# A change to a kernel

A Trainium2 kernel in raw Bass. Each change is traced through the code before it is run; then its result is given, and at the end why.

## The inputs

From the reference program:

~~~python
D_MODEL = 1024
BATCH = 1
SEQ = 512
DEPTH = 1
HEAD_DIM = 64
N_HEADS = 8
N_KV_HEADS = 2
GROUP = N_HEADS // N_KV_HEADS
WINDOW = 128
BLOCK = 128
ATTN_SCALE = HEAD_DIM ** -0.5
ATTN_WIDTH = N_HEADS * HEAD_DIM
KV_WIDTH = N_KV_HEADS * HEAD_DIM
CONV_GROUPS = 8
CONV_WIDTH = CONV_GROUPS * 64
CONV_K = 3
IN_WIDTH = ATTN_WIDTH + 2 * KV_WIDTH + 3 * CONV_WIDTH + 2 * D_MODEL
D_FF = 2816
FFN_CONV_K = 3
NORM_EPS = 1e-5
DEPTH_2 = 2
CHUNK = 64
MIX_WIDTH = D_MODEL
ATT_HEADS = 8
ATT_HEAD_DIM = 64
ATT_WIDTH = ATT_HEADS * ATT_HEAD_DIM
LEFT_CHUNKS = 8
BAND = (LEFT_CHUNKS + 1) * CHUNK
REL_CLIP = 256
RET_HEADS = 4
RET_HEAD_DIM = 128
RET_WIDTH = RET_HEADS * RET_HEAD_DIM
SPLIT_WIDTHS = (ATT_WIDTH, ATT_WIDTH, ATT_WIDTH, ATT_WIDTH,
                RET_WIDTH, RET_WIDTH, RET_WIDTH, RET_WIDTH)
IN_WIDTH_2 = sum(SPLIT_WIDTHS)
EPS = 1e-6
ROPE_BASE = 10000.0
NEG_INF = -1e30
_drawn_inputs = setup_inputs
def setup_inputs(seed=0):
    out = dict(first_inputs(seed))
    for name, value in second_inputs(seed + 1).items():
        if name != "x":
            out[name + "_2"] = value
    return out
def setup_inputs(seed=0):
    import zlib
    import numpy as np
    out = dict(_drawn_inputs(seed))
    spreads = {}
    factors = {'sinks': 7.599, 'ffn_norm': 2.922, 'rel_bias_2': 8.0, 'final_gain_2': 2.867}
    for name, (base, spread) in spreads.items():
        noise = np.random.default_rng([zlib.crc32(name.encode()), seed]).standard_normal(out[name].shape)
        drawn = base * np.exp(spread * noise) if base else spread * noise
        out[name] = __import__('jax').numpy.asarray(drawn.astype(out[name].dtype))
    for name, factor in factors.items():
        out[name] = (out[name] * factor).astype(out[name].dtype)
    return out
~~~

## The kernel

This version passes the check below. Parts that the changes do not touch are left out, as marked.

~~~python
from contextlib import ExitStack
import numpy as np
import concourse.bass as bass
from concourse import mybir
ACT = mybir.ActivationFunctionType
ALU = mybir.AluOpType
F32 = mybir.dt.float32
F32R = mybir.dt.float32r
I32 = mybir.dt.int32
AX = mybir.AxisListType
MASKED = -1e30
WARM = 10
ROUND = float(1.5 * 2 ** 23)
WH, WL, Z = 0, 3072, 6144
XH, XL = Z, Z + 4096
# ... lines 16 to 27 left out
XBH, XBL = Z + 22528, Z + 26624
# ... lines 29 to 52 left out
SLOTS = ["q1", "k1", "g0", "g1", "q2", "k2", "v4", "v5", "g2", "q3", "k3", "g3", "q4", "k4", "v6",
         "v7", "q5", "k5", "g4", "q6", "k6", "q7", "k7", "g5", "g6", "g7"]
POOL_LOW = {f"{l}{u}" for l in range(2) for u in ("q0", "v7", "k5", "q6", "q7", "k7", "g5", "g6", "g7")}
def tall(w, c0, nk=8, k0=0):
    return [(w, [(128 * (k0 + k), 128)], c0, 128) for k in range(nk)]
# ... lines 58 to 126 left out
class Queues:
# ... lines 128 to 131 left out
    def put(self, engine, name, after, fn, sem=None, step=1):
        if name is not None:
# ... lines 134 to 139 left out
        self.q[engine].append((name, [self.at[w] for w in after], fn, sem, step))
    def A(self, name, after, fn):
        self.put("scalar", name, after, fn)
    def V(self, name, after, fn):
        self.put("vector", name, after, fn)
    def G(self, name, after, fn):
        self.put("gpsimd", name, after, fn)
    def T(self, name, after, fn):
        self.put("tensor", name, after, fn)
    def dma(self, name, after, out, src, sem, engine="sync"):
        self.put(engine, name, after, lambda e: e.dma_start(out, src), sem=sem, step=16)
    def emit(self, engine, e, sems):
        waited = {}
        for name, waits, fn, sem, step in self.q[engine]:
# ... lines 154 to 157 left out
            inst = fn(e)
            if name is not None:
                inst.then_inc(sems[sem], step)
def two_blocks_kernel(nc, w_units, consts, dmat, x, x_rows, pvec, positions, rel, gain, out, stop=None):
# ... lines 162 to 164 left out
    index = {k: i for i, k in enumerate(keys)}
    NU = len(keys)
    ctx = ExitStack()
    with ctx:
# ... lines 169 to 173 left out
        A, V, G, T, dma = Q.A, Q.V, Q.G, Q.T, Q.dma
        def R(c, n=512, p0=0, p1=128):
            return RA[p0:p1, c:c + n]
        def Rf(c, n=512, p0=0, p1=128):
            return RA[p0:p1, c:c + n].bitcast(F32)
        def F(c, n=512, p0=0, p1=128):
            return FA[p0:p1, c:c + n]
# ... lines 181 to 186 left out
        def bank(b, n=512, c=0, p0=0, p1=128):
# ... lines 188 to 194 left out
        def copy(dst, src):
            return lambda eng: eng.activation(dst, src, ACT.Copy)
        def func(dst, src, f, scale=1.0, bias=0.0, accum=None):
            if accum is None:
                return lambda eng: eng.activation(dst, src, f, bias=bias, scale=scale)
            return lambda eng: eng.activation(dst, src, f, bias=bias, scale=scale, accum_out=accum)
# ... lines 201 to 210 left out
        def ts(dst, src, s1, op0, s2=None, op1=None):
            if s2 is None:
# ... lines 213 to 223 left out
        def free(x, *names):
            held.discard(x)
            freed[x] = list(names)
        def in_step(chains):
            chains = [c for c in chains if c is not None]
            while chains:
                chains = [c for c in chains if next(c, 0) is None]
        def staggered(chains):
            chains = list(chains)
            for n in range(len(chains) + 1):
                if n < len(chains):
                    next(chains[n], 0)
                if n:
                    in_step([chains[n - 1]])
        later = []
        def catch_up(n):
            in_step([later.pop(0)() for _ in range(min(n, len(later)))])
        midway = []
        def at_half():
            jobs = midway[:]
            del midway[:]
            for job in jobs:
                job()
        issued = [0]
        prepared = [0]
        w_slot = {u: (WH + 1024 * (u % 3), WL + 1024 * (u % 3)) for u in range(NU)}
        f3 = index["f3"]
        for n in range(4):
            w_slot[f3 + n] = (XH + 2048 * n, XH + 2048 * n + 1024)
        w_slot[f3 + 4] = (QK, QK + 1024)
        def load_to(u):
            while issued[0] <= min(u, NU - 1):
                v = issued[0]
                n = widths[v]
                dma(f"raw.{v}", [f"wl.{v - 3}"] if v >= 3 else [], F(RAW + 1024 * (v % 3), n),
                    w_units[v][:, 0:n], f"raw{v % 3}")
                issued[0] += 1
        def prepare_to(u):
            while prepared[0] <= min(u, NU - 1):
                v = prepared[0]
                load_to(v)
                n = widths[v]
                h, l = w_slot[v]
                wait = [f"raw.{v}"]
                if 3 <= v < f3:
                    wait.append(f"gemm.{keys[v - 3]}")
                if v == f3:
                    wait.append("gemm.1g7")
                if v == f3 + 4:
                    wait.append("1s.10.1")
                A(f"wh.{v}", wait, copy(R(h, n), F(RAW + 1024 * (v % 3), n)))
# ... lines 275 to 290 stand in the diff
                if xafter is not None:
                    after = after + xafter(k)
                mm3(bank(b), R(h + 128 * k, 128), R(l + 128 * k, 128), R(xh(k)), R(xl(k)),
                    k == 0, k == nk - 1, after, f"gemm.{key}" if k == nk - 1 else None)
                if k == nk // 2 - 1:
                    at_half()
        def gemm_pair(keys_, banks, xh, xl, nk=8, xafter=None):
            us = [unit(keys_[0]), index[keys_[1]]]
            for k in range(nk):
                for key, u, b in zip(keys_, us, banks):
                    h, l = w_slot[u]
                    after = [f"wl.{u}"] + take(f"bank{b}") if k == 0 else []
                    if xafter is not None:
                        after = after + xafter(k)
                    mm3(bank(b), R(h + 128 * k, 128), R(l + 128 * k, 128), R(xh(k)), R(xl(k)),
                        k == 0, k == nk - 1, after, f"gemm.{key}" if k == nk - 1 else None)
                at_half()
        def gemm_wide(key, ks, banks, xh, xl, first, last, xafter):
            u = unit(key)
            h, l = w_slot[u]
            for i, k in enumerate(ks):
                for m, b in enumerate(banks):
                    after = xafter(k)
                    if m == 0 and (i == 0 or u == 1):
                        after = after + [f"wl.{u}.{i}" if u == 1 else f"wl.{u}"]
                    if first and i == 0:
                        after = after + take(f"bank{b}")
                    c = 512 * i + 128 * m
                    fin = i == 1 and m == len(banks) - 1
                    mm3(bank(b), R(h + c, 128), R(l + c, 128), R(xh(k)), R(xl(k)),
                        first and i == 0, last and i == 1, after, f"gemm.{key}" if fin else None)
                if i == 0:
                    at_half()
        def gemm_first(key, banks, xh, xl):
            h, l = w_slot[0]
            for i in range(2):
                halves = ((h, xh, [f"xh.{i}", f"wh.0.{i}"]), (h, xl, [f"xl.{i}"]), (l, xh, [f"wl.0.{i}"]))
                for n, (w, xop, after) in enumerate(halves):
                    for m, b in enumerate(banks):
                        fin = f"gemm.{key}" if i == 1 and n == 2 and m == 3 else None
                        T(fin, after if m == 0 else [], mmul(bank(b), R(w + 512 * i + 128 * m, 128), R(xop(i)),
                                                             i == 0 and n == 0, False))
        def token_major(key, ks, places, colw, first, last, xafter=None, high=XH, low=XL):
            u = unit(key)
            hw, lw = w_slot[u]
            n = 0
            for i, k in enumerate(ks):
                for t in range(4):
                    b, c = places[t]
# ... lines 340 to 342 left out
                    if xafter is not None:
                        after = after + xafter(k)
# ... lines 345 to 374 left out
        def col_rstd(tag, ms, dst, tmp, after, n=4):
# ... lines 376 to 380 left out
        def bit_rstd(tag, ss, ms, dst, tmp, after, scale, eps, E=G):
            if ss is not None:
# ... lines 383 to 389 left out
            for n in range(3):
                last = tag if n == 2 else f"{tag}.y{n}"
                E(f"{tag}.t{n}", [prev], mul(t, F(ms, 4), y))
                if E is V:
# ... lines 394 to 459 left out
        for t in range(2):
            load_rows(t)
        HB, NSINK, SS, MS, RC, TMP = columns(16), columns(8), columns(4), columns(4), columns(4), columns(4)
        zero("z1a", K2A, 512, [])
        zero("z1", K2B, 512, [])
        V("one", [], lambda e: e.memset(F(TMP, 4), 1.0))
        A("table", ["one"], func(F(RC, 4), F(TMP, 4), ACT.Exp))
        xh = lambda k: XH + 512 * k
        xl = lambda k: XL + 512 * k
        x0h = lambda k: X0H + 512 * k
        x0l = lambda k: X0L + 512 * k
        for n in range(WARM):
            T(None, ["z1a"] if n == 0 else [], mmul(bank(7), R(K2A, 128), R(K2A), True, True))
        def first_operand(k):
            gain = F(PV + PV_G1 + k, 1)
            A(f"xh.{k}", [f"x.{k}", "pvec"], func(R(x0h(k)), F(H + 512 * k), ACT.Copy, scale=gain))
            V(f"xl.{k}", [f"xh.{k}"], stt(R(x0l(k)), F(H + 512 * k), gain, Rf(x0h(k)), ALU.mult, ALU.subtract))
        def square_rows(t):
            A(f"ss.{t}", [f"rows.{t}"], func(F(XIN + 1024 * t, 1024), F(XIN + 1024 * t, 1024), ACT.Square, accum=F(SS + t, 1)))
        for v in range(2):
            for i in range(2):
                c = 1024 * v + 512 * i
                first_operand(2 * v + i)
                A(f"wh.{v}.{i}", [f"raw.{v}.{i}"], copy(R(WH + c), F(RAW + c)))
                V(f"wl.{v}.{i}", [f"wh.{v}.{i}"], sub(R(WL + c), F(RAW + c), Rf(WH + c)))
            Q.at[f"wl.{v}"] = Q.at[f"wl.{v}.1"]
            if v == 0:
                load_to(3)
                for t in range(2, 4):
                    load_rows(t)
        prepared[0] = 2
        first_operand(4)
        first_operand(5)
        prepare_to(2)
        first_operand(6)
        first_operand(7)
        V("nsink", ["pvec"], ts(F(NSINK, 8), F(PV + PV_SINK, 8), -1.0, ALU.mult))
        V("hb", ["pvec"], ts(F(HB, 16), F(PV + PV_BIN + 18, 16), 0.5, ALU.mult))
        def stacked_q(key, b, qa, qb, after, bias=None, scale=1.0, src=None):
            of = (lambda p: bank(b, 512, 0, p, p + 64)) if src is None else (lambda p: F(src[0], 512, p, p + 64))
            for n, (q, p) in enumerate(((qa, 0), (qb, 64))):
                f = ACT.Copy if bias is None else ACT.Identity
                bb = 0.0 if bias is None else F(bias, 1, p, p + 64)
                A(f"{key}.h{n}", after, func(R(q, 512, p, p + 64), of(p), f, scale=scale, bias=bb))
            yield
            for n, (q, p) in enumerate(((qa, 0), (qb, 64))):
                dst, hi = R(q, 512, 64 - p, 128 - p), Rf(q, 512, p, p + 64)
                if bias is None:
# ... lines 508 to 524 stand in the diff
                if bias is None:
# ... lines 526 to 533 stand in the diff
        def stacked_v(key, b, dst, after):
            src = bank(b).rearrange("p (h d) -> p h d", h=8)
            d = lambda c: steps(R(dst + c, 64), [[128, 8], [1, 64]])
            return src, d(0), d(64)
        def normalise(tag, k, gain_col, ready, read, engine=V):
            t, tn = t_slot()
            V(f"{tag}.f{k}", [ready] + take(tn), stt(F(t), F(H + 512 * k), F(gain_col + k, 1), F(RB), ALU.mult, ALU.mult))
            A(f"{tag}.h{k}", [f"{tag}.f{k}", read], copy(R(xh(k)), F(t)))
            yield
            engine(f"{tag}.l{k}", [f"{tag}.h{k}"], sub(R(xl(k)), F(t), Rf(xh(k))))
            free(tn, f"{tag}.l{k}")
        NORMALISED = ([], [0, 1], [2, 3], [4, 5, 6, 7])
        qb = [1, 2, 3, 4]
        bin_ = PV + PV_BIN
        def spread_rstd():
            spread("rb", RC, 0, ["rc"])
            A("rn", ["rb"], copy(F(RB), bank(0)))
            free("bank0", "rn")
        def normal(k):
            return normalise("x0", k, PV + PV_G1, "rn", "rn", G if k in (1, 3, 5) else V)
        def scaled(key, b, dst, room):
            V(f"{key}.n", [f"gemm.{key}", "rn"] + room, mul(F(dst), bank(b), F(RB)))
            free(f"bank{b}", f"{key}.n")
        def q_scale(m):
            V(f"qn.{m}", ["gemm.q.w3", "rn", "ss.3"], mul(F(QT + 512 * m), bank(qb[m]), F(RB)))
            free(f"bank{qb[m]}", f"qn.{m}")
        def q_split(m):
            yield from stacked_q(f"q{m}", qb[m], QA + 512 * m, QB + 512 * m, [f"qn.{m}"], bin_ + m, src=(QT + 512 * m, f"qt{m}"))
        def k_evacuate():
            t, tn = t_slot()
            scaled("k", 5, t, take(tn))
            yield from stacked_k("k", 5, K1A, K1B, K2A, K2B, ["k.n"], "z1", bin_ + 4, src=(t, tn))
        def v_evacuate():
            t, tn = t_slot()
            scaled("v", 6, t, take(tn))
            A("vf", ["v.n"], func(F(VF), F(t), ACT.Identity, bias=F(bin_ + 5, 1)))
            free(tn, "vf")
            yield
        def early_gate(w, m, b, c, col):
            gemm_tall(f"{w}{m}", b, x0h, x0l)
            def evacuate():
                scaled(f"{w}{m}", b, c, [])
                yield
                A(f"{w}t.{m}", [f"{w}{m}.n"], func(F(c), F(c), ACT.Tanh, scale=0.5, bias=F(HB + col + m, 1)))
            return evacuate()
        gemm_first("q.w0", qb, x0h, x0l)
        square_rows(0)
        square_rows(1)
        prepare_to(3)
        square_rows(2)
        square_rows(3)
        bit_rstd("rc", SS, MS, RC, TMP, ["ss.3"], 1.0 / 1024, 1e-5, V)
        for g in range(1, 4):
            if g == 3:
                midway.append(spread_rstd)
            gemm_wide(f"q.w{g}", [2 * g, 2 * g + 1], qb, x0h, x0l, False, g == 3, lambda k: [f"xl.{k}"])
        dma("mask", ["ss.3"], F(MASK, 256), consts[1:3].rearrange("a p q -> p a q"), "c2")
        staggered([normal(0)])
        gemm_tall("k", 5, x0h, x0l)
        for m in range(4):
            q_scale(m)
        staggered([q_split(0), normal(1), q_split(1)])
        gemm_tall("v", 6, x0h, x0l)
        staggered([k_evacuate(), normal(2), q_split(2)])
        gate = early_gate("ga", 0, 1, TG0, 0)
        staggered([v_evacuate(), normal(3), q_split(3), gate])
        gate = early_gate("gc", 0, 2, TG0 + 512, 8)
        staggered([normal(4), gate, normal(5)])
        gate = early_gate("ga", 1, 3, TG1, 0)
        staggered([normal(6), gate, normal(7)])
        gate = early_gate("gc", 1, 4, TG1 + 512, 8)
        staggered([gate])
        stages = [(n, g) for n in range(4) for g in range(2)]
        DEN, ND, RD, SE = columns(8), columns(8), columns(8), columns(8)
        small = lambda base, s, n=4: F(base + 4 * (s % 2), n)
        def a_scores(s):
            n, g = stages[s]
            k0 = 128 * max(n - 1, 0)
            nk = 128 * (n + 1) - k0
            for t in range(4):
# ... lines 614 to 620 stand in the diff
            n, g = stages[s]
            nk = 256 if n else 128
            mc = MASK if n else MASK + 128
            pb = P1 + 1024 * (s % 2)
            for t in range(4):
                b = 4 + t // 2
                head = 4 * g + t
                after = [f"S.{s}.{2 * (t // 2) + 1}", "mask"] + take(f"s1.{t}")
                V(f"m.{s}.{t}", after, lambda e, t=t, b=b, head=head: e.tensor_tensor_reduce(
                    F(S1 + 256 * t, nk), bank(b, nk, 256 * (t % 2)), F(mc, nk), -0.125,
                    F(NSINK + head, 1), ALU.add, ALU.min, small(ND + t, s, 1)))
                if t % 2:
                    free(f"bank{b}", f"m.{s}.{t}")
                A(f"e.{s}.{t}", [f"m.{s}.{t}"] + take(f"p1.{s % 2}.{t}"), func(
                    F(pb + 256 * t, nk), F(S1 + 256 * t, nk), ACT.Exp, scale=-1.0,
                    bias=small(ND + t, s, 1), accum=small(DEN + t, s, 1)))
                free(f"s1.{t}", f"e.{s}.{t}")
            V(f"sm.{s}", [f"m.{s}.3"], add(small(SE, s), F(PV + PV_SINK + 4 * g, 4), small(ND, s)))
            A(f"se.{s}", [f"sm.{s}"], func(small(SE, s), small(SE, s), ACT.Exp))
            yield
            V(f"dn.{s}", [f"se.{s}"], add(small(RD, s), small(SE, s), small(DEN, s)))
            V(f"rd.{s}", [f"dn.{s}"], recip(small(RD, s), small(RD, s)))
            for t in range(4):
                G(f"pn.{s}.{t}", [f"rd.{s}"], ts(F(pb + 256 * t, nk), F(pb + 256 * t, nk),
                                                 small(RD + t, s, 1), ALU.mult))
            a_move(s)
        def a_move(s):
            n, g = stages[s]
            nk = 256 if n else 128
            cut = lambda ap: steps(ap, [[256, 4], [1, nk]])
            dma(f"pm.{s}", [f"pn.{s}.3"] + take(f"pr.{s % 2}"), cut(Rf(PR + 1024 * (s % 2), 1)),
                cut(F(P1 + 1024 * (s % 2), 1)), f"pm{s % 2}")
            for t in range(4):
                free(f"p1.{s % 2}.{t}", f"pm.{s}")
        def a_transpose(s):
            n, g = stages[s]
            pr = PR + 1024 * (s % 2)
            for j in range(2 if n else 1):
                b = 6 + j
                for t in range(4):
                    after = [f"pm.{s}", "identr"] + take(f"bank{b}") if t == 0 else []
                    T(f"pT.{s}.{j}" if t == 3 else None, after,
                      turn(bank(b, 128, 128 * t), R(pr + 256 * t + 128 * j, 128)))
            free(f"pr.{s % 2}", f"pT.{s}.{1 if n else 0}")
        def a_split(s):
            n, g = stages[s]
            blocks = range(2 if n else 1)
            for j in blocks:
# ... lines 669 to 686 left out
        def both_halves(tag, after, head, dst):
            p, o = 64 * head, 64 - 64 * head
            A(f"{tag}.o", after, func(F(dst, 512, p, p + 64), bank(3, 512, 0, o, o + 64), ACT.Copy))
# ... lines 690 to 703 left out
        def a_slot(s, evacuate):
# ... lines 705 to 714 left out
            for c in (fin, split, fin, soft, split, evac):
                next(c, 0)
# ... lines 717 to 719 left out
        for t in range(4):
            for w in ("cc", "cx", "cb"):
                key = f"{w}{t}"
                b = slot % 3
                gemm_tall(key, b, xh, xl, 8, (lambda k: [f"x0.l{k}"]) if slot == 0 else None)
# ... lines 725 to 728 left out
                prepare_to(index[key] + 3)
                def evacuate(w=w, t=t, b=b, key=key):
                    if w == "cc":
                        A(f"cc.{t}", [f"gemm.{key}"] + take("cc"), func(F(CC), bank(b), ACT.Identity,
                                                                       bias=F(bin_ + 10 + t, 1)))
                        free(f"bank{b}", f"cc.{t}")
                    elif w == "cx":
# ... lines 736 to 740 left out
                        A(f"c2.{t}", [f"cu.{t}"] + take("cv"), func(F(CV), F(U1), ACT.Copy, scale=tap(2)))
# ... lines 742 to 768 left out
        def g_step(fn):
            prev = f"tr.{gi[0]}" if gi[0] else "tr.p"
            gi[0] += 1
            G(f"tr.{gi[0]}", [prev], fn)
# ... lines 773 to 818 left out
        for m in range(8):
            for w, tab, col in (("ga", tga, 0), ("gc", tgc, 8)) if m < 6 else ():
                key = f"{w}{m + 2}"
                b = next_bank(B8)
                gemm_tall(key, b, xh, xl)
                A(f"{w}t.{m + 2}", [f"gemm.{key}"] + take(f"{w}{(m + 2) % 4}"), func(
                    F(tab(m + 2)), bank(b), ACT.Tanh, scale=0.5, bias=F(HB + col + m + 2, 1)))
# ... lines 826 to 829 left out
            u = unit(f"br{m}")
# ... lines 831 to 847 left out
        def squares(tag, m, after, acc, engine=V):
# ... lines 849 to 856 left out
        def residual(done, b, m, gain_col, tag, xread):
# ... lines 858 to 861 left out
            A(f"{tag}g.{m}", [f"{tag}h.{m}", xread], func(R(xh(m)), F(H + 512 * m), ACT.Copy, scale=gain))
            yield
            V(f"{tag}l.{m}", [f"{tag}g.{m}"], stt(R(xl(m)), F(H + 512 * m), gain, Rf(xh(m)), ALU.mult, ALU.subtract))
        mh = lambda k: MH + 512 * k
        ml = lambda k: ML + 512 * k
        def project(tag, banks, xh, xl, nk, xafter, job):
            gemm_pair([f"{tag}0", f"{tag}1"], banks[:2], xh, xl, nk, xafter)
            later.append(lambda: job(0, banks[0]))
            later.append(lambda: job(1, banks[1]))
            for m in range(2, 8):
                gemm_tall(f"{tag}{m}", banks[m], xh, xl, nk)
# ... lines 873 to 879 left out
        def ffn_half(j, w, b, done, first=False):
# ... lines 881 to 891 left out
            A(f"t2{nm}.{j}", [done] + take(f"c{nm}{j % 2}"), func(F(cb), u(512), ACT.Copy, scale=tap(2)))
# ... lines 893 to 916 left out
        for g in range(4):
            gemm_wide(f"u.w{g}", [2 * g, 2 * g + 1], ub, xh, xl, g == 0, g == 3, raw_x)
# ... lines 919 to 931 left out
        def up_pair(j):
            for w, nm in ((0, "ug"), (1, "uv")):
                b = next_bank(B8)
                gemm_tall(f"{nm}{j}", b, xh, xl, 8, (lambda k: [f"x2.l{k}"]) if j == 2 else None)
# ... lines 936 to 947 left out
        for part in range(3):
# ... lines 949 to 953 left out
            if part < 2:
                for m in range(8):
                    b = next_bank(B8)
                    gemm_tall(f"d{part}.{m}", b, lambda k: gh(ks[0] + k), lambda k: gl(ks[0] + k), 8,
# ... lines 958 to 968 left out
        def final_1(m, b):
# ... lines 970 to 974 left out
            A(f"fg.{m}", [f"fh.{m}", "gg", "gemm.d1.7"], func(R(XBH + 512 * m), F(H + 512 * m), ACT.Copy, scale=gain))
# ... lines 976 to 982 left out
            V(f"fl.{m}", [f"fg.{m}"], stt(R(XBL + 512 * m), F(H + 512 * m), gain, Rf(XBH + 512 * m), ALU.mult, ALU.subtract))
# ... lines 984 to 996 left out
        for l in range(2):
# ... lines 998 to 1001 left out
            raw_h, raw_l = (XBH, XBL) if l == 0 else (XH, XL)
            def normal_of(k):
                return normalise(f"{pre}x", k, gcol, f"{pre}rn", "gemm.uv21" if l == 0 else f"gemm.{l}v{k // 2}")
            def rounds(chains):
                for _ in range(2):
                    for c in chains:
                        next(c, 0)
            def normal(ks):
                staggered(normal_of(k) for k in ks)
# ... lines 1011 to 1057 left out
            if l == 0:
                gemm_tall("0k0", 7, lambda k: XBH + 512 * k, lambda k: XBL + 512 * k)
            else:
                gemm_tall(f"{l}q0", 6, xh, xl, 8, normed)
            def split_values(places):
                for t in places:
                    src, dh, dl = stacked_v("av", t, AV + 1024 * t, [])
                    rc = F(rcol + t, 1)
                    A(f"{pre}avh.{t}", [f"gemm.{l}v3", f"{pre}rcol"], func(dh, src, ACT.Copy, scale=rc))
# ... lines 1067 to 1072 left out
            def evac_qk(i, w, b, key):
                cols = item_cols(i)
                after = [f"gemm.{key}"]
                room = take(f"qk{i % 2}{w}")
                if i == 0 and l == 0:
                    t, tn = t_slot()
                    V(f"{key}.n", after + ["0rn"] + take(tn), mul(F(t), bank(b), F(RB)))
                    free(f"bank{b}", f"{key}.n")
                    after, place = [f"{key}.n"] + room, (t, tn)
                    if w == "q":
                        yield from stacked_q(key, b, cols[0], cols[1], after, scale=0.125, src=place)
                    else:
                        yield from stacked_k(key, b, cols[2], cols[3], cols[4], cols[5], after, "z2", src=place)
                    return
                if i < 4:
                    if w == "q":
                        yield from stacked_q(key, b, cols[0], cols[1], after + room, scale=0.125)
                    else:
                        yield from stacked_k(key, b, cols[2], cols[3], cols[4], cols[5], after + room, "z2")
                    return
                h, lo = cols[0:2] if w == "q" else cols[2:4]
                t, tn = t_slot()
                t2, tn2 = t_slot()
                V(f"{key}.a", after + ["cos"] + take(tn), mul(F(t), bank(b), F(COS)))
                V(f"{key}.b", ["sin"] + take(tn2), mul(F(t2, 512, 64, 128), bank(b, 512, 0, 0, 64), F(SIN, 512, 0, 64)))
                V(f"{key}.c", [], mul(F(t2, 512, 0, 64), bank(b, 512, 0, 64, 128), F(SIN, 512, 64, 128)))
                free(f"bank{b}", f"{key}.c")
                (G if w == "q" else V)(f"{key}.f", [f"{key}.c"], add(F(t), F(t), F(t2)))
                free(tn2, f"{key}.f")
                yield
                A(f"{key}.h", [f"{key}.f"] + room, copy(R(h), F(t)))
                yield
                (G if w == "q" else V)(f"{key}.l", [f"{key}.h"], sub(R(lo), F(t), Rf(h)))
                free(tn, f"{key}.l")
            def evac_gate(i, b, key):
                t, tn = t_slot()
                A(f"{key}.t", [f"gemm.{key}"] + take(tn), func(F(t), bank(b), ACT.Tanh, scale=0.5))
                yield
                V(f"{pre}gt.{i}", [f"{key}.t"] + take(f"sg{i % 2}"), stt(
                    F(SG + 512 * (i % 2)), F(t), 1.0, bank(b), ALU.add, ALU.mult))
                free(f"bank{b}", f"{pre}gt.{i}")
                free(tn, f"{pre}gt.{i}")
            def load_head(h):
                if h < 8:
                    src = bass.AP(rel.tensor, rel.offset + (l * 8 + h) * 768 + 129, [[1, 128], [1, 512]])
                    dma(f"{pre}hk.{h}", take(f"hk{h % 2}") + ["sin"], F(HK + 512 * (h % 2)), src, f"hk{h % 2}")
                else:
                    dma(f"{pre}D.{h}", take(f"dt{h % 2}") + ["sin"], F(DT + 512 * (h % 2)), dmat[h - 8], f"dt{h % 2}")
            def half_scores(h, half):
                item = h // 2 if h < 8 else h - 4
                cols = item_cols(item)
                for n, i in enumerate(((3, 0), (2, 1))[half]):
                    b = 4 + n
                    w = 128 * (i + 1)
# ... lines 1127 to 1133 stand in the diff
                        j = 3 - i
                        mm3(bank(b, w), R(cols[2] + 128 * j, 128), R(cols[3] + 128 * j, 128),
                            R(cols[0] + 128 * j, w), R(cols[1] + 128 * j, w), True, True, after, name)
                if half == 1 and (h % 2 == 1 or h >= 8):
                    free(f"qk{item % 2}q", f"{pre}s.{h}.1")
                    free(f"qk{item % 2}k", f"{pre}s.{h}.1")
            def half_soft(h, half):
                pair = ((3, 0), (2, 1))[half]
                for n, i in enumerate(pair):
                    b = 4 + n
                    w = 128 * (i + 1)
                    pc = PB + hoff[i]
                    if h >= 8:
                        V(f"{pre}pn.{h}.{i}", [f"{pre}s.{h}.{i}", f"{pre}D.{h}"] + take(f"pb{i}"),
                          mul(F(pc, w), bank(b, w), F(DT + 512 * (h % 2), w)))
                        free(f"bank{b}", f"{pre}pn.{h}.{i}")
                        continue
                    sc = SB + hoff[i]
                    nm = F(NM + i, 1)
                    hk = HK + 512 * (h % 2) + 127 + 128 * i
                    V(f"{pre}m.{h}.{i}", [f"{pre}s.{h}.{i}", f"{pre}hk.{h}", "fill.3"] + take(f"sb{i}"),
                      lambda e, sc=sc, w=w, b=b, hk=hk, nm=nm: e.tensor_tensor_reduce(
                          F(sc, w - 64), bank(b, w - 64), steps(F(hk, 1), [[-1, w - 64]]), -1.0, 3.0e38,
                          ALU.add, ALU.min, nm))
                    V(f"{pre}M.{h}.{i}", [f"{pre}m.{h}.{i}"],
                      lambda e, sc=sc, w=w, b=b, hk=hk, i=i: e.tensor_tensor_reduce(
                          F(sc + w - 64, 64, 64, 128), bank(b, 64, w - 64, 64, 128),
                          steps(F(hk - w + 64, 1, 64, 128), [[-1, 64]]), -1.0, F(NM + i, 1, 64, 128),
                          ALU.add, ALU.min, F(NM + i, 1, 64, 128)))
                    free(f"bank{b}", f"{pre}M.{h}.{i}")
                    A(f"{pre}e.{h}.{i}", [f"{pre}M.{h}.{i}"] + take(f"pb{i}"), func(
                        F(pc, w), F(sc, w), ACT.Exp, scale=-1.0, bias=nm, accum=F(DE + i, 1)))
                    free(f"sb{i}", f"{pre}e.{h}.{i}")
                yield
                if h < 8:
                    for i in pair:
                        V(f"{pre}r.{h}.{i}", [f"{pre}e.{h}.{i}"], recip(F(RD2 + i, 1), F(DE + i, 1)))
                    for i in pair:
                        w = 128 * (i + 1)
                        pc = PB + hoff[i]
                        G(f"{pre}pn.{h}.{i}", [f"{pre}r.{h}.{i}"], ts(F(pc, w), F(pc, w), F(RD2 + i, 1), ALU.mult))
                    dma(f"{pre}pm.{h}.{half}", [f"{pre}pn.{h}.{i}" for i in pair] + take(f"tp{half}"),
                        U(TP + 640 * half, 640).bitcast(F32), F(PB + 640 * half, 640), f"pm{half}")
                    for i in pair:
                        free(f"pb{i}", f"{pre}pm.{h}.{half}")
                if half == 1:
                    last = f"{pre}pn.{h}.1" if h >= 8 else f"{pre}M.{h}.1"
                    free(f"{'hk' if h < 8 else 'dt'}{h % 2}", last)
                    if h + 2 < 12:
                        load_head(h + 2)
            def half_turn(h, half):
                for n, i in enumerate(((3, 0), (2, 1))[half]):
# ... lines 1186 to 1194 left out
            def half_split(h, half):
                parts = []
                for n, i in enumerate(((3, 0), (2, 1))[half]):
# ... lines 1198 to 1261 left out
                        midway.append(scale_and_gate)
                def scale_and_gate():
                    t, tn = t_slot()
                    spread(f"{pre}n{h}.rb", RC, 7, [f"{pre}n{h}"])
                    V(f"{pre}on.{h}", [f"{pre}n{h}.rb", f"{pre}oc.{h}"] + take(tn), mul(F(t), F(OB), bank(7)))
                    free("ob", f"{pre}on.{h}")
                    free("bank7", f"{pre}on.{h}")
                    V(f"{pre}yg.{i}", [f"{pre}on.{h}", f"{pre}gt.{i}"], mul(F(t), F(t), F(SG + 512 * (i % 2))))
                    free(f"sg{i % 2}", f"{pre}yg.{i}")
                    def split():
                        A(f"{pre}yh.{i}", [f"{pre}yg.{i}", f"{pre}o.7"], copy(R(YRH + 512 * n), F(t)))
                        V(f"{pre}yl.{i}", [f"{pre}yh.{i}"], sub(R(YRL + 512 * n), F(t), Rf(YRH + 512 * n)))
                        free(tn, f"{pre}yl.{i}")
                    later.append(split)
                midway.append(statistics)
            scores_at = {}
            for h in range(8):
                scores_at.setdefault(2 * h, []).append((h, 0))
                scores_at.setdefault(2 * h + 1, []).append((h, 1))
            for h, (s0, s1) in zip(range(8, 12), RET_SLOTS):
                scores_at.setdefault(s0, []).append((h, 0))
                scores_at.setdefault(s1, []).append((h, 1))
            def pieces_after(s, evacuate=lambda: iter(())):
                lag = lambda d, ret: [p for p in scores_at.get(s - d, []) if (p[0] >= 8) == ret]
                vals = [h for (h, half) in lag(3, False) + lag(2, True) if half == 1]
                turns = lag(2, False) + lag(1, True)
                news = scores_at.get(s, [])
                for h in vals:
                    head_values(h)
                for h, half in turns:
                    half_turn(h, half)
                for h, half in news:
                    half_scores(h, half)
                evac = evacuate()
                if any(h >= 8 for h, half in news) and not any(h < 8 for h, half in turns):
                    next(evac, 0)
                fins = [head_finish(h) for h in vals]
                splits = [half_split(h, half) for h, half in turns]
                soft = [half_soft(h, half) for h, half in news]
                old = later[:]
                for c in fins + splits + fins + splits + soft:
                    next(c, 0)
                in_step([evac] + soft + fins)
                for job in old:
                    later.remove(job)
                    job()
            for h in range(2):
                load_head(h)
# ... lines 1310 to 1318 stand in the diff
                staggered([evac_qk(0, "q", 6, "1q0"), evac_qk(0, "k", 7, "1k0")])
            for s, name in enumerate(SLOTS):
                key = f"{l}{name}"
                i = int(name[1])
                if name[0] == "v":
                    part, gg = (i - 4) // 2, i % 2
                    if gg == 0:
                        b0, b1 = next_bank(G3), next_bank(G3)
                        places = [(b0, 0), (b0, 256), (b1, 0), (b1, 256)]
                    token_major(key, range(4 * gg, 4 * gg + 4), places, 256, gg == 0, gg == 1)
                    def evacuate(part=part, gg=gg, places=places, key=key):
                        if gg == 0:
                            return
                        yield
                        for two in range(2):
                            pair = (2 * two, 2 * two + 1)
                            col = lambda t: 512 * t + 256 * part
                            for t in pair:
                                bt, ct = places[t]
                                A(f"{pre}rvh.{part}.{t}", [f"gemm.{key}"], copy(R(RVH + col(t), 256), bank(bt, 256, ct)))
                            for t in pair:
                                bt, ct = places[t]
                                V(f"{pre}rvl.{part}.{t}", [f"{pre}rvh.{part}.{pair[1]}"], sub(
                                    R(RVL + col(t), 256), bank(bt, 256, ct), Rf(RVH + col(t), 256)))
                            free(f"bank{bt}", f"{pre}rvl.{part}.{t}")
                else:
                    b = next_bank(G3)
                    gemm_tall(key, b, xh, xl, 8, normed if s == 0 and l == 0 else None)
                    def evacuate(name=name, i=i, b=b, key=key):
                        yield from evac_gate(i, b, key) if name[0] == "g" else evac_qk(i, name[0], b, key)
                prepare_to(index[key] + 3)
                pieces_after(s, evacuate)
                if l == 0 and 2 <= s < 10:
                    scale_residual(s - 2)
            if stop == f"mix{l}":
                return finish()
            yh = lambda k: YAH + 512 * k if k < 4 else YRH + 512 * (k - 4)
            yl = lambda k: YAL + 512 * k if k < 4 else YRL + 512 * (k - 4)
            yafter = lambda k: [f"{pre}yl.{k}"]
            n = len(SLOTS)
            if l == 0:
                r0, r1, r2 = (next_bank(G3) for _ in range(3))
                ob2 = [r0, r1, 6, 4]
                for g in range(4):
                    gemm_wide(f"p.w{g}", [2 * g, 2 * g + 1], ob2, yh, yl, g == 0, g == 3, yafter)
                    pieces_after(n + g)
                free("n3", *freed.pop("acc"))
                for m in range(4):
                    later.append(lambda m=m: residual("gemm.p.w3", ob2[m], m, PV_GN + 8, "n3", "gemm.0g7"))
                for m in range(4, 8):
                    b = [5, r2, 3, 7][m - 4]
                    gemm_tall(f"p{m}", b, yh, yl)
# ... lines 1371 to 1421 left out
            def f_finish(t, last=False):
# ... lines 1423 to 1443 left out
                A(f"fo.{t}.0", [f"fr.{t}", f"fk.{t}"], func(low, low, ACT.Copy, scale=F(rc, 1)))
# ... lines 1445 to 1449 left out
            for k in range(8):
                u = unit(f"f{k}")
# ... lines 1452 to 1463 left out
            for half in range(2):
                for k in range(8):
                    f_mm(2, half, k, index[f"f{k}"])
            for t in range(3):
                f_finish(t)
            for k in range(8):
                f_mm(3, 0, k, index[f"f{k}"])
            for c, tag in ((0, "f.3.1a"), (256, None)):
                for k in range(8):
                    f_mm(3, 1, k, index[f"f{k}"], c, 256, tag)
# ... lines 1474 to 1492 left out
def lay_out(inputs):
    a = {k: np.asarray(v) for k, v in inputs.items()}
    src = {"w_in": a["w_in"][0], "w_attn_branch": a["w_attn_branch"][0], "w_conv_branch": a["w_conv_branch"][0],
           "w_out": a["w_out"][0], "w_up": a["w_up"][0], "w_down": a["w_down"][0]}
# ... lines 1497 to 1501 left out
    for n, (_, blocks) in enumerate(units):
# ... lines 1503 to 1541 left out
~~~

## The check

Each version is built for the chip and then run in the instruction-level simulator with its race detector on. The run must end, and the outputs must be finite and agree with the reference within bounds. A version can fail by a data race, a semaphore race, a deadlock, NaN or inf, wrong values, a read of memory that it has not written, or a refusal by the build. The simulator fills memory that was never written with NaN and refuses most reads of bytes that still belong to an earlier tile.

## Change 1, to the kernel above

~~~diff
--- before.py
+++ after.py
@@ -275,16 +275,16 @@
                 (G if keys[v] in POOL_LOW else V)(f"wl.{v}", [f"wh.{v}"], sub(R(l, n), F(RAW + 1024 * (v % 3), n), Rf(h, n)))
                 prepared[0] += 1
                 load_to(v + 3)
-        def unit(key):
+        def unit(key, lead=2):
             u = index[key]
-            prepare_to(u + 2)
+            prepare_to(u + lead)
             return u
         def mm3(o, sh, sl, mh, ml, start, stop_, after=(), name=None):
             T(None, after, mmul(o, sh, mh, start, False))
             T(None, [], mmul(o, sh, ml, False, False))
             T(name, [], mmul(o, sl, mh, False, stop_))
-        def gemm_tall(key, b, xh, xl, nk=8, xafter=None):
-            u = unit(key)
+        def gemm_tall(key, b, xh, xl, nk=8, xafter=None, lead=2):
+            u = unit(key, lead)
             h, l = w_slot[u]
             for k in range(nk):
                 after = [f"wl.{u}"] + take(f"bank{b}") if k == 0 else []
@@ -508,17 +508,14 @@
                     fn = stt(dst, of(p), scale, hi, ALU.mult, ALU.subtract)
                 else:
                     fn = stt(dst, of(p), F(bias, 1, p, p + 64), hi, ALU.add, ALU.subtract)
-                V(f"{key}.l{n}", [f"{key}.h1"], fn)
+                V(f"{key}.l{n}", [f"{key}.h1" if src is None else f"{key}.h{n}"], fn)
             free(f"bank{b}" if src is None else src[1], f"{key}.l1")
         def stacked_k(key, b, k1a, k1b, k2a, k2b, after, zeroed, bias=None, src=None):
             of = (lambda p: bank(b, 512, 0, p, p + 64)) if src is None else (lambda p: F(src[0], 512, p, p + 64))
-            n = 0
-            for k1, p in ((k1a, 0), (k1b, 64)):
-                for d in (p, 64 - p):
-                    f = ACT.Copy if bias is None else ACT.Identity
-                    bb = 0.0 if bias is None else F(bias, 1, p, p + 64)
-                    A(f"{key}.h{n}", after, func(R(k1, 512, d, d + 64), of(p), f, bias=bb))
-                    n += 1
+            for n, (k1, p, d) in enumerate(((k1a, 0, 0), (k1b, 64, 64), (k1a, 0, 64), (k1b, 64, 0))):
+                f = ACT.Copy if bias is None else ACT.Identity
+                bb = 0.0 if bias is None else F(bias, 1, p, p + 64)
+                A(f"{key}.h{n}", after, func(R(k1, 512, d, d + 64), of(p), f, bias=bb))
             yield
             for n, (k1, k2, p) in enumerate(((k1a, k2a, 0), (k1b, k2b, 64))):
                 dst, hi = R(k2, 512, p, p + 64), Rf(k1, 512, p, p + 64)
@@ -526,8 +523,8 @@
                     fn = sub(dst, of(p), hi)
                 else:
                     fn = stt(dst, of(p), F(bias, 1, p, p + 64), hi, ALU.add, ALU.subtract)
-                V(f"{key}.l{n}", [f"{key}.h3", zeroed], fn)
-            free(f"bank{b}" if src is None else src[1], f"{key}.l1")
+                V(f"{key}.l{n}", [f"{key}.h3" if src is None else f"{key}.h{n}", zeroed], fn)
+            free(f"bank{b}" if src is None else src[1], f"{key}.l1", f"{key}.h3")
         def stacked_scores(o, q, k1, k2, i, k0, nk, after, name):
             T(None, after, mmul(o, R(q + 128 * i, 128), R(k1 + k0, nk), True, False))
             T(name, [], mmul(o, R(q + 128 * i, 128), R(k2 + k0, nk), False, True))
@@ -614,7 +611,7 @@
                 b = 4 + t // 2
                 after = take(f"bank{b}") if t % 2 == 0 else []
                 if s == 0:
-                    after = after + ["k.l1", "q3.l1"]
+                    after = after + ["k.l1", "k.h3", "q3.l1"]
                 stacked_scores(bank(b, nk, 256 * (t % 2)), (QA, QB)[g] + 512 * t, (K1A, K1B)[g], (K2A, K2B)[g], n,
                                k0, nk, after, f"S.{s}.{t}")
         def a_softmax(s):
@@ -1127,7 +1124,7 @@
                     after = take(f"bank{b}")
                     name = f"{pre}s.{h}.{i}"
                     if h < 8:
-                        after = after + [f"{l}q{item}.l1", f"{l}k{item}.l1"]
+                        after = after + [f"{l}q{item}.l1", f"{l}k{item}.l1", f"{l}k{item}.h3"]
                         stacked_scores(bank(b, w), cols[h % 2], cols[2 + h % 2], cols[4 + h % 2], i, 0, w, after, name)
                     else:
                         after = after + [f"{l}q{item}.l", f"{l}k{item}.l"]
@@ -1310,9 +1307,15 @@
             G3 = [0, 1, 2]
             ring[0] = 0
             if l == 0:
-                rounds([normal_of(5), normal_of(6), evac_qk(0, "k", 7, "0k0")])
-                gemm_tall("0q0", 6, lambda k: XBH + 512 * k, lambda k: XBL + 512 * k)
-                rounds([normal_of(7), evac_qk(0, "q", 6, "0q0")])
+                five, six, seven = normal_of(5), normal_of(6), normal_of(7)
+                k0 = evac_qk(0, "k", 7, "0k0")
+                for c in (five, six, k0, five, seven, six, k0):
+                    next(c, 0)
+                gemm_tall("0q0", 6, lambda k: XBH + 512 * k, lambda k: XBL + 512 * k, lead=1)
+                q0 = evac_qk(0, "q", 6, "0q0")
+                for c in (q0, seven, q0):
+                    next(c, 0)
+                prepare_to(index["0q0"] + 2)
                 split_values(range(2, 4))
             else:
                 gemm_tall("1k0", 7, xh, xl)
~~~

### Trace

1. The hunks in order.
 - `unit`/`gemm_tall` gain `lead`, which sets how far `prepare_to` runs ahead. It touches the three weight slots, the three RAW slots and the scalar, vector/gpsimd and sync queues.
 - `stacked_q`: `.l{n}` waits `.h{n}` instead of `.h1` when `src` is given.
 - `stacked_k`: the four scalar copies are reordered. `.l{n}` waits `.h{n}` instead of `.h3` when `src` is given. The release now names `.l1` and `.h3`.
 - `a_scores` at `s == 0` adds `k.h3`.
 - `half_scores` adds `{l}k{item}.h3`.
 - The `l == 0` head of the second block replaces two `rounds` by hand-written steps, uses `lead=1` for `0q0` and adds a later `prepare_to`.

2. `stacked_q` with `src`. For n=0, p=0, `h0` writes `qa[0:64]`; `l0` reads the source at [0:64] and `qa[0:64]`, and writes `qa[64:128]`. For n=1, p=64, `h1` writes `qb[64:128]`; `l1` reads that and writes `qb[0:64]`. Each low half therefore reads only what its own `h{n}` wrote. While `l0` runs, `h1` may still be writing `qb[64:128]`, which is another buffer. Both sides read the source only. The slot is released by `l1`, which waits `h1`. The Trainium skill's PSUM page calls the ScalarE and VectorE queues strict FIFO, and the names are counts on the engine's semaphore, so `h1` and `l1` cover `h0` and `l0`. Closed.

3. Could a vector read of PSUM now meet a scalar read of the same bank? The Trainium skill's PSUM page makes even read against read in one bank and quadrant a collision. Items 1 to 3 and `1q0`/`1k0` pass no `src`, and there the conditional keeps `.h1` and `.h3`. `0q0`, `0k0`, `k` and `q{m}` have `src` in SBUF, written by `{key}.n` or `qn.{m}`. The relaxed wait applies only where no bank is read.

4. `stacked_k`, new order: `h0` is k1a [0:64] from source [0:64]; `h1` is k1b [64:128] from [64:128]; `h2` is k1a [64:128] from [0:64]; `h3` is k1b [0:64] from [64:128]. The old loop gave the same four source and destination pairs, with p selecting the source and d the destination, so every quarter is still written. `l0` has p=0, reads `k1a[0:64]`, written by `h0`, and writes `k2a[0:64]`. `l1` has p=64, reads `k1b[64:128]`, written by `h1`, and writes `k2b[64:128]`. Without the reorder `h1` would have been k1a's duplicate; with it the names match. During `l0`, `h2` may write `k1a[64:128]`, which is on other partitions, and during `l1`, `h3` writes `k1b[0:64]`, also disjoint. Both SBUF inputs of each low op start at p, hence in one quadrant. Closed.

5. Does a K2 write now come too early against the previous reader? The copies wait `after`, with `room` included for `0k0`. `h0` carries that wait, and `l0`/`l1` follow `h0`/`h1`, so `room` is still ahead of them. `zeroed` stays in the list.

6. Source slot reuse. `h2` and `h3` read the t slot and are no longer covered by `l1`. The release is `free(src[1], l1, h3)`, stored as `freed[x] = list(names)`. The next user has `take(tn)` on its first write, as in `scaled("v", 6, t, take(tn))` and `normalise`. `h3` covers the scalar readers and `l1` the vector ones. The body of `take` is left out, but `free("n3", *freed.pop("acc"))` shows that a release may hold a list of names. Closed.

7. Who reads K1 and depended on `l1` alone? In block one, `stacked_scores` at stage 0 waits `k.l1`, `k.h3` and `q3.l1`. Stages 1 to 7 follow on the tensor queue, whose waits run ahead of them, and the data is by then complete. In block two, `half_scores` with h<8 has item h//2, 0 to 3. The name `{l}k{item}.h3` is made by `stacked_k` under keys `0k0`, `1k0` and `{l}k1`..`{l}k3`, because `evac_qk` takes that path for `i < 4`. Items 4 to 7 use `.l` in the other branch and get no added name. The names exist when `put` looks them up: item 0 before the slot loop, and the others at slots before their scores, where their `.l1` was already required. Closed.

8. Generator counts at `l == 0`. `five`: steps 1 and 4 of the first loop. `six`: second and sixth. `k0`: third and seventh. `seven`: fifth there, then second in the later loop. `q0`: first and third of the later loop. `normalise` has one yield, and `stacked_q`/`stacked_k` one each through `yield from`; two calls finish every one. `0x.l7` is therefore put before the first `normed` GEMM in the slot loop.

9. Temporary slots. Acquisition order was five, six, k0, seven, q0, and it remains so. The greatest number held was three (five, six, k0). Now five is released before seven is acquired, giving six, k0, seven: three again. By q0, six and k0 are released, so two are held. On a ring of three, seven takes five's slot, waiting `0x.l5`, and that op waited `0x.h5`. No rise in the count; the body of `t_slot` is left out.

10. Order on vector: f5, f6, `0k0.n`, l5, f7, l6, `0k0.l0`, `0k0.l1`, `0q0.n`, l7, `0q0.l0`, `0q0.l1`. On scalar: h5, h6, `0k0.h0..3`, h7, `0q0.h0`, `0q0.h1`. Is there a cycle? f7 waits l5 at most, earlier on vector. h7 waits f7 and `gemm.uv21`, an earlier tensor op. `0k0.l*` need scalar copies that need `0k0.n`, already ahead. `0q0.n` waits `gemm.0q0`, whose operands are raw XBH/XBL and `wl` of `0q0`; f7 and l7 are not among them. All edges point backwards. H block 7 is only read by f7, as before.

11. `lead=1`. `prepare_to(u + 1)` still covers u, so `wl.{u}` exists when `gemm_tall` looks it up. Unit u+2 is prepared by `prepare_to(index["0q0"] + 2)` after the evacuation; its `wh` waits `raw` and `gemm.{keys[v - 3]}`, the key just before `0q0` in the list, an earlier GEMM. Which key that is lies in left-out lines, but the old call used the same one earlier. The first slot GEMM calls `unit` with the default lead, so nothing reaches a GEMM unprepared. `prepare_to` counts monotonically, so slot and RAW order are unchanged.

12. Could the delayed prepare block a load? `load_to(v + 3)` puts `raw.{v+3}` behind `wl.{v}`, just put. No other DMA is put between the old and new places in the hunk, so sync order is the same. `wl` on vector now stands behind `0q0.l1`, which depends on GEMMs already queued. No cycle.

13. Weighing. The riskiest new access is the pair of scalar copies `h2`/`h3`, still running while the low halves proceed. Their readers are ordered by `k.h3` and `{l}k{item}.h3`, and their source by `free(..., f"{key}.l1", f"{key}.h3")`. Arithmetic is unchanged and no buffer is added. What remains is a proxy wait on `.l1` in left-out lines. The forecast is a pass.

Verdict before the run: it passes the check (chance of passing: 88 in 100).

### Result

The version passed the check.

## Why change 1 passed

A near version failed with a data race:

~~~text
PsumBankConflict: PSUM bank conflict (core 0): DVE READ(ps1) and the earlier Activation READ(ps1) both use PSUM bank 1, partitions 0-31, and nothing orders them: the earlier instruction is Activation instruction #437 and engine DVE is only synchronized with Activation instructions through #435.
Prior Instruction I-1594 : ACT Activation out=[dt.float32r@RA_set+2384896:[[36864, 64], [1, 512]]] in=[dt.float32@ps1_set:[[512, 64], [1, 512]], 0, 1, 0] func=ActivationFunctionType.Copy  update:S[s_scalar]++1
[cut]
~~~

From that version to this one:

~~~diff
--- before.py
+++ after.py
@@ -509,5 +509,5 @@
                 else:
                     fn = stt(dst, of(p), F(bias, 1, p, p + 64), hi, ALU.add, ALU.subtract)
-                V(f"{key}.l{n}", [f"{key}.h{n}"], fn)
+                V(f"{key}.l{n}", [f"{key}.h1" if src is None else f"{key}.h{n}"], fn)
             free(f"bank{b}" if src is None else src[1], f"{key}.l1")
         def stacked_k(key, b, k1a, k1b, k2a, k2b, after, zeroed, bias=None, src=None):
@@ -524,5 +524,5 @@
                 else:
                     fn = stt(dst, of(p), F(bias, 1, p, p + 64), hi, ALU.add, ALU.subtract)
-                V(f"{key}.l{n}", [f"{key}.h{n}", zeroed], fn)
+                V(f"{key}.l{n}", [f"{key}.h3" if src is None else f"{key}.h{n}", zeroed], fn)
             free(f"bank{b}" if src is None else src[1], f"{key}.l1", f"{key}.h3")
         def stacked_scores(o, q, k1, k2, i, k0, nk, after, name):
~~~

The change could most easily have broken where `stacked_k` gets no `src` and so reads PSUM on both engines. Then `of` returns `bank(b, 512, 0, p, p + 64)`. `h0` and `h2` both read bank partitions from 0, and `l0` reads that half on VectorE. The line `[f"{key}.h3" if src is None else f"{key}.h{n}", zeroed]` keeps `l0` behind every copy. The original kernel had `[f"{key}.h3", zeroed]`.

The near version waited only `f"{key}.h{n}"`. Its message shows a DVE read and Activation #437 reading bank 1, partitions 0-31, with DVE synchronized only through #435. #437 is `h2`: its output offset 2384896 is 64 rows of 36864 plus 25600, so it writes from partition 64 what it reads from partition 0. #435 is then `h0` and the DVE read is `l0`: the gap of two fits, a plain Copy with scale 1 is not the 0.125-scaled q copy, and `h1` and `h3` read from partition 64.

The deciding rule is in the message and in the Trainium skill's PSUM page: ScalarE and VectorE reads of one bank and quadrant collide. With `src`, the source is SBUF, and each low half reads only what its own `h{n}` wrote. The added `h3` names cover the later readers. In `stacked_q`, `h1` and `l0` read different quadrants.

On a chip. No chip run of this version is shown, and a pass in the simulator leaves that open.

The trace in hindsight. The forecast was right. Step 3 decided it: it asked about a scalar and a vector read of one bank and closed it with the `src is None` conditionals; the near run confirms that danger. Step 4 correctly matched the reordered copies to `l0` and `l1`.

Step 10 is false in "f7 waits l5 at most": `normalise` gives f7 `[ready] + take(tn)`, so it also waits `0rn`; no cycle follows.

Step 6 (`take`), step 9 ("a ring of three", `t_slot`), step 11 (the key order) and step 12 (jobs that `at_half` may run) rested on left-out lines. The pass settles, for the simulator, the slot release, the prepare order and the absence of a deadlock. Step 13 ranked the `h2`/`h3` readers above the bank reads that the near run shows to be the sharper risk.

To carry over. When a VectorE wait is relaxed from the last ScalarE copy to an earlier one, check whether the remaining copies read the same PSUM bank and quadrant as the VectorE instruction, even though both only read; relax it only where the source is SBUF or the banks or quadrants differ.
